# A change to a kernel

A Trainium2 kernel in raw Bass for eight cores. Each change is traced through the code before it is run; then its result is given, and at the end why.

## The inputs

From the reference program:

~~~python
D_MODEL = 1024
BATCH = 16
SEQ = 4096
DEPTH = 1
GRID_W = 64
CTX_LEN = 256
POOL_WIDTH = 512
POOL_WINDOWS = (2, 4, 8, 16)
POOL_GROUPS = len(POOL_WINDOWS)
POOL_GC = POOL_WIDTH // POOL_GROUPS
N_HEADS = 16
N_KV_HEADS = 4
GROUP = N_HEADS // N_KV_HEADS
HEAD_DIM = 64
ATTN_WIDTH = N_HEADS * HEAD_DIM
KV_WIDTH = N_KV_HEADS * HEAD_DIM
WINDOW = 128
Q_BLOCK = 128
ROPE_BASE = 10000.0
ROPE_AXIS_DIM = HEAD_DIM // 2
EPS = 1e-6
NEG_INF = -1e30
SPLITS = (POOL_WIDTH, POOL_WIDTH, ATTN_WIDTH, KV_WIDTH, KV_WIDTH, ATTN_WIDTH, 2 * D_MODEL)
IN_WIDTH = POOL_WIDTH * 2 + ATTN_WIDTH * 2 + KV_WIDTH * 2 + 2 * D_MODEL
K_OFF = 2 * POOL_WIDTH + ATTN_WIDTH
V_OFF = K_OFF + KV_WIDTH
kernel_name = "hybrid_pool_window_gqa_dit_block"
def setup_inputs(seed: int = 0) -> dict:
    key = jax.random.key(seed)
    ks = jax.random.split(key, 16)
    f32 = jnp.float32
    nrm = lambda k, shp, s: jax.random.normal(k, shp, f32) * s
    return {
        "x": nrm(ks[0], (BATCH, SEQ, D_MODEL), 1.0),
        "c": nrm(ks[1], (BATCH, D_MODEL), 1.0),
        "ctx": nrm(ks[2], (BATCH, CTX_LEN, D_MODEL), 1.0),
        "c_ctx": nrm(ks[3], (D_MODEL,), 1.0),
        "w_mod": nrm(ks[4], (DEPTH, D_MODEL, 3 * D_MODEL), 0.5 * D_MODEL ** -0.5),
        "b_mod": nrm(ks[5], (DEPTH, 3 * D_MODEL), 0.02),
        "norm_pre_g": 1.0 + nrm(ks[6], (DEPTH, D_MODEL), 0.05),
        "norm_post_g": 1.0 + nrm(ks[7], (DEPTH, D_MODEL), 0.05),
        "w_in": nrm(ks[8], (DEPTH, D_MODEL, IN_WIDTH), D_MODEL ** -0.5),
        "pool_w": nrm(ks[9], (DEPTH, POOL_GROUPS, POOL_GC, POOL_GC), POOL_GC ** -0.5),
        "pool_scale": 0.5 + nrm(ks[10], (DEPTH, POOL_WIDTH), 0.1),
        "sink": nrm(ks[11], (DEPTH, N_HEADS), 0.5),
        "w_branch_a": nrm(ks[12], (DEPTH, POOL_WIDTH, D_MODEL), POOL_WIDTH ** -0.5),
        "w_branch_b": nrm(ks[13], (DEPTH, ATTN_WIDTH, D_MODEL), ATTN_WIDTH ** -0.5),
        "w_out": nrm(ks[14], (DEPTH, D_MODEL, D_MODEL), D_MODEL ** -0.5),
    }
~~~

## The kernel

This version passes the check below. Parts that the changes do not touch are left out, as marked.

~~~python
import numpy as np
from contextlib import ExitStack
import concourse.bass as bass
import concourse.mybir as mybir
from concourse.ap import AP
from concourse.bass_utils import run_bass_kernel_spmd
F32 = mybir.dt.float32
BF16 = mybir.dt.bfloat16
AF = mybir.ActivationFunctionType
ALU = mybir.AluOpType
D = 1024
NCORES = 8
BPC = 2
CTX = 256
# ... lines 15 to 17 left out
POOL_WINDOWS = (2, 4, 8, 16)
# ... lines 19 to 40 left out
def mask_tables():
# ... lines 42 to 45 left out
    m[:, 0:128] = np.where(np.where(lo, p <= q, q <= p), BIG, 0.0)
    m[:, 128:192] = np.where(lo & (q[:, 0:64] <= p), BIG, 0.0)
# ... lines 48 to 54 stand in the diff
k_mul q_mul msk_dn va_dn gb_dn ga_dn den_dn rec_dn yb_dn gA_dn gB_dn o_gn o_ev o_st n_ss md_dn ya_p ya_dn
sc_dn row_dn fin_dn end_dn wp_dn mdc_dn foldV_cp gt_dn ybT_cp
mh_dn sc0_dn sel_dn id_dn one_dn k_cmb q_cmb pl_op mg_dn n_rs o_rs xe_dn
c_ld bm_ld gp_ld sk_ld ed_ld gr_ld ps_ld pw_ld mk_ld xw_ld
wm0_ld wm1_ld wm2_ld wm3_ld wm4_ld wm5_ld
w0_ld w2_ld w3_ld w4_ld w5_ld w6_ld w7_ld w8_ld w9_ld w10_ld wa_ld wb_ld wo_ld
st0_ld st1_ld st2_ld st3_ld x0_ld x1_ld rope_ld rope1_ld rope2_ld
xr_ld gg_ld ggs_st y_st yl_st hT_tr ybT_tr mgT_tr
""".split()
def build_program(L):
    NT = L // 128
    TT = BPC * NT
    NR, NV, NH, NS = 4, 3, 4, 4
# ... lines 68 to 92 left out
    def view(t, off, dims):
        a = t[:]
        return AP(a.tensor, a.offset + off, [[a.ap[0][0], 128]] + [list(d) for d in dims])
    def pview(t, p0, pn, off, dims):
        a = t[p0:p0 + pn]
        return AP(a.tensor, a.offset + off, [[a.ap[0][0], pn]] + [list(d) for d in dims])
# ... lines 99 to 104 left out
    with es:
        S = {n: es.enter_context(nc.semaphore(n)) for n in SEMS}
        def sb(name, shape, dt):
            return es.enter_context(nc.sbuf_tensor("s_" + name, list(shape), dt))
        W = sb("W", [128, NWB, 8, 512], BF16)
# ... lines 110 to 121 left out
        kTc = [sb(f"kTc{i}", [128, 2, CTX], BF16) for i in range(2)]
# ... lines 123 to 127 left out
        hT = [sb(f"hT{i}", [128, 8, 128], BF16) for i in range(NH)]
        qT = [sb(f"qT{i}", [128, 2, 4, 128], BF16) for i in range(2)]
        scr = [sb(f"scr{i}", [128, 512], F32) for i in range(NS)]
        ub = sb("ub", [128, 512], F32)
        kTo = sb("kTo", [128, 2, 128], BF16)
        kTp = sb("kTp", [128, NV, 2, 128], BF16)
# ... lines 134 to 137 left out
        sA = sb("sA", [128, 4, 142], F32)
        sB = sb("sB", [128, 3, 140], F32)
        ttmp = sb("ttmp", [128, 512], BF16)
        Gb = sb("Gb", [128, D], BF16)
        Ga = sb("Ga", [128, 512], BF16)
        Tm = [sb(f"Tm{i}", [128, 512], BF16) for i in range(2)]
        PT = sb("PT", [128, 5, 4, 512], BF16)
        ya = sb("ya", [128, 512], BF16)
# ... lines 146 to 148 left out
        mg = sb("mg", [128, D], BF16)
        mgT = sb("mgT", [128, 8, 128], BF16)
        small = sb("small", [128, 48], F32)
        pb = [es.enter_context(nc.psum_tensor(f"pb{i}", [128, 512], F32)) for i in range(8)]
        pbT = [t[:].bitcast(BF16) for t in pb]
# ... lines 154 to 157 left out
        STAGE = [f32_at(PT, 2048, [[1, D]]), f32_at(PT, 3072, [[1, D]]), f32_at(Wa, 0, [[1, D]]), f32_at(Wa, 1024, [[1, D]])]
        WM = [f32_at(wmf[0], 0, [[512, 8], [1, 512]]), f32_at(wmf[1], 0, [[512, 8], [1, 512]]),
              f32_at(W, 7 * 2048, [[512, 8], [1, 512]]), f32_at(W, 9 * 2048, [[512, 8], [1, 512]])]
        WM += WM[:2]
        def rope_at(t, x, n):
            if t in (1, 2):
                return f32_at(mgT, (t - 1) * 256 + x * 128, [[0, n], [1, 128]])
            return f32_at(ropet, x * 128, [[0, n], [1, 128]])
        def xpv(off, g0, ng, n):
# ... lines 167 to 182 stand in the diff
        def ends(t):
            return t % NT == 0, t % NT == NT - 1
        def pl_cnt(t):
            return 4 * (t + 1) + sum(4 for u in range(t + 1) if u % NT in (0, NT - 1))
# ... lines 187 to 190 left out
        def xe_cnt(t):
            return sum((1 if u % NR == NR - 1 and (u + 1) % NT else 0) + (1 if u % NR == 0 else 0) for u in range(t + 1))
        def pe_program(pe):
            def tok(out, h, blk, c0, n):
                for k in range(8):
                    ins = pe.matmul(out=out, lhsT=h[:, k, :], rhs=W[:, blk, k, c0:c0 + n], start=(k == 0), stop=(k == 7))
                return ins
            def feat(bank, h, blk, nch, first=None):
                for c in range(nch):
                    for k in range(8):
                        if first is not None and c == 0:
                            pe.wait_ge(S["md_dn"], first + k + 1)
                        ins = pe.matmul(out=bank[:, c * 128:(c + 1) * 128], lhsT=W[:, blk, k, c * 128:(c + 1) * 128], rhs=h[:, k, :], start=(k == 0), stop=(k == 7))
                return ins
            def turn(out, src, ks=range(8)):
                for k in ks:
                    ins = pe.transpose(out=out[:, k * 128:(k + 1) * 128], in_=src[:, k * 128:(k + 1) * 128], identity=ident[:])
                return ins
            def mod_mm(blk):
                bank = pb[BMOD[blk] if blk < 4 else BGATE[blk - 4]]
                for k in range(8):
                    for j in range(4):
                        ins = pe.matmul(out=bank[32 * j:32 * j + 32, 0:128], lhsT=sc[:, k * 32:(k + 1) * 32], rhs=WM[blk][:, k, j * 128:(j + 1) * 128],
# ... lines 214 to 228 left out
            def kv(t):
# ... lines 230 to 232 left out
                bank = pb[bkv(t)]
                feat(bank, h, 0, 2, first=8 * t if t < 2 else None)
                tok(bank[:, 256:512], h, 0, 256, 256).then_inc(S["kv_mm"], 1)
            def xa(t):
                feat(pb[bxa(t)], hT[t % NH], 1, 4).then_inc(S["xa_mm"], 1)
            def q(t, i):
                feat(pb[bq(t, i)], hT[t % NH], 2 + i, 4).then_inc(S["q_mm"], 1)
# ... lines 240 to 243 left out
            def gm(t, i):
                tok(pb[BGM[i]][:], hT[t % NH], 7 + i, 0, 512).then_inc(S["gm_mm"], 1)
            def A(t, rd):
                if rd == 0:
                    pe.wait_ge(S["ya_dn"], t + 1)
                for k in range(4):
                    ins = pe.matmul(out=pb[ba(t, rd)][:], lhsT=ya[:, k * 128:(k + 1) * 128], rhs=Wa[:, k, rd * 512:(rd + 1) * 512], start=(k == 0), stop=(k == 3))
                ins.then_inc(S["A_mm"], 1)
            def B(t, rd):
                if rd == 0 and t < FRONT:
                    pe.wait_ge(S["ybT_cp"], t + 1)
                elif rd == 0:
                    pe.wait_ge(S["ybT_tr"], 16 * (t - FRONT + 1))
                for k in range(8):
                    ins = pe.matmul(out=pb[BB[rd]][:], lhsT=ybT[:, k, :], rhs=Wb[:, k, rd * 512:(rd + 1) * 512], start=(k == 0), stop=(k == 7))
                ins.then_inc(S["B_mm"], 1)
            def out(t, nb, bank, src):
                for k in range(8):
                    ins = pe.matmul(out=pb[bank][:], lhsT=src[:, k, :], rhs=Wo[:, k, nb * 512:(nb + 1) * 512], start=(k == 0), stop=(k == 7))
                ins.then_inc(S["o_mm"], 1)
            def scores(p, v):
                first, last = ends(p)
# ... lines 266 to 296 stand in the diff
                for r in range(4):
                    for v in range(5):
                        ins = pe.matmul(out=bank[:, r * 128:r * 128 + 65], lhsT=PT[:, v, g, r * 128:(r + 1) * 128], rhs=vals[v], start=(v == 0), stop=(v == 4))
                ins.then_inc(S["pv_mm"], 1)
# ... lines 301 to 327 left out
            for k in range(8):
# ... lines 329 to 344 left out
                for g in range(4):
                    ins = pe.matmul(out=pb[BFOLD[k]][:, g * 128:(g + 1) * 128], lhsT=view(PT, g * 1024 + k * 128, [[1, 128]]), rhs=mg[:, g * 128:(g + 1) * 128],
# ... lines 347 to 362 left out
            pe.wait_ge(S["trf_cp"], 5)
            mod_mm(4).then_inc(S["gate_mm"], 1)
# ... lines 365 to 372 stand in the diff
            pe.wait_ge(S["w5_ld"], 16)
            gb(0, 1)
            for p in range(TT):
# ... lines 376 to 387 stand in the diff
                        pe.wait_ge(S["mgT_cp"], p - 1)
                    if p <= 2 and p + 1 < TT:
# ... lines 390 to 417 stand in the diff
                    else:
# ... lines 419 to 477 stand in the diff
                pv(p, 1)
# ... lines 479 to 507 stand in the diff
                        pe.wait_ge(S["md_dn"], 8 * 4)
                    pe.wait_ge(S["mg_dn"], 2 * p)
# ... lines 510 to 544 stand in the diff
            def n_sc(n, src):
                act.wait_ge(S["n_rs"], n + 1)
                act.activation(out=xsb[:], in_=src, func=AF.Copy, scale=small[:, 2:3]).then_inc(S["n_sc"], 1)
            def turn_front(i, dst):
                act.wait_ge(S["trf_mm"], i + 1)
                act.activation(out=AP(dst.tensor, dst.offset, [list(dst.ap[0]), [1, D]]), in_=pbT[BTRF[i]], func=AF.Copy).then_inc(S["trf_cp"], 1)
            def ctx_kv(i, b, j):
                act.wait_ge(S["ctx_mm"], i + 1)
# ... lines 553 to 559 stand in the diff
                if t >= 4:
# ... lines 561 to 573 stand in the diff
                act.wait_ge(S["gb_mm"], 2 * t + i + 1)
                if i == 1:
                    act.wait_ge(S["gb_dn"], 2 * t + 1)
                elif t >= 1:
                    act.wait_ge(S["ga_dn"], t)
                tanh(ttmp[:], BGB[i]).then_inc(S["gb_th"], 1)
            def gm(t, i):
                act.wait_ge(S["gm_mm"], 4 * t + i + 1)
                if i >= 2:
                    act.wait_ge(S["gA_dn"] if i == 2 else S["gB_dn"], 2 * t + 1)
                elif t >= 1:
                    act.wait_ge(S["gA_dn"] if i == 0 else S["gB_dn"], 2 * t)
                tanh(Tm[i % 2][:], BGM[i]).then_inc(S["gm_th"], 1)
            def o_sq(t, nb, bank):
                act.wait_ge(S["o_mm"], 2 * t + nb + 1)
                if nb == 0:
                    act.wait_ge(S["gb_dn"], 2 * min(t + 2, TT - 1) + 2)
                    if t >= 1:
                        act.wait_ge(S["o_st"], t)
                act.wait_ge(S["o_sq"], 2 * t + nb) if t or nb else None
                act.activation(out=ttmp[:], in_=pb[bank][:], func=AF.Square, accum_out=small[:, 3 + nb:4 + nb]).then_inc(S["o_sq"], 1)
# ... lines 595 to 625 left out
            xa(0)
# ... lines 627 to 635 left out
            for p in range(TT):
# ... lines 637 to 659 stand in the diff
                    if t - 1 > FRONT:
                        act.wait_ge(S["hT_tr"], 16 * (t - 1 - FRONT))
                    elif t > 2:
                        act.wait_ge(S["trx_mm"], t - 2)
# ... lines 664 to 670 stand in the diff
                    gm(p - 1, 2)
                    if p > 1:
                        gm(p - 1, 3)
                act.wait_ge(S["ga_mm"], p + 1)
                act.wait_ge(S["gb_dn"], 2 * p + 2)
                if O:
                    act.wait_ge(S["o_sq"], 2 * (p - 1))
                tanh(ttmp[:], BGA).then_inc(S["ga_th"], 1)
                if P:
                    act.wait_ge(S["ga_dn"], p + 1)
                    gb(p + 1, 0)
                if p == 1:
                    gm(0, 3)
                if p in (1, 2):
                    act.wait_ge(S["tmg_mm"], p)
                    if p == 1:
                        act.wait_ge(S["q_mul"], 12)
                    else:
                        act.wait_ge(S["o_mm"], 2)
                    act.activation(out=view(mgT, 0, [[1, 1024]]), in_=pbT[BTM], func=AF.Copy).then_inc(S["mgT_cp"], 1)
                if P:
                    gb(p + 1, 1)
            t = TT - 1
# ... lines 694 to 707 stand in the diff
                dve.tensor_scalar_add(out=small[:, 1:2], in0=small[:, 0:1], scalar1=float(D * EPS)).then_inc(S["n_ss"], 1)
            def row(blk):
# ... lines 710 to 712 left out
                dve.tensor_copy(out=scr[blk % 2][:, 0:128], in_=pb[BMOD[blk]][:, 0:128]).then_inc(S["row_dn"], 1)
            def fin(blk):
# ... lines 715 to 717 left out
                dve.tensor_tensor(out=view(xr, 304 + blk * 16, [[4, 4], [1, 4]]), in0=view(pb[BFIN[blk]], blk * 16, [[4, 4], [1, 4]]),
                                  in1=view(xr, 368 + blk * 4, [[1, 4], [0, 4]]), op=ALU.add).then_inc(S["fin_dn"], 1)
            def modulate(dst, src, j, sem, ks=range(8)):
                for k in ks:
                    dve.tensor_scalar(out=dst[:, k, :], in0=src(k), scalar1=gs[:, k * 4 + j:k * 4 + j + 1], scalar2=sh[:, k * 4 + j:k * 4 + j + 1],
                                      op0=ALU.mult, op1=ALU.add).then_inc(S[sem], 1)
            def mod_ctx(i, j):
                h = CT[j]
                dve.wait_ge(S["trf_cp"], [1, 2, 5, 6][i])
# ... lines 727 to 733 stand in the diff
                    dve.wait_ge(S["rope_ld"], 16 * max(1, t - 1))
                if t >= 1:
                    dve.wait_ge(S["q_cmb"], 2 * t)
                bank = pb[bkv(t)]
                dve.tensor_tensor(out=view(s, 0, [[128, 2], [1, 128]]), in0=view(bank, 0, [[128, 2], [1, 128]]), in1=rope_at(t, 0, 2), op=ALU.mult)
                dve.tensor_tensor(out=view(s, 256, [[128, 2], [1, 128]]), in0=view(bank, 128, [[-128, 2], [1, 128]]), in1=rope_at(t, 1, 2), op=ALU.mult).then_inc(S["k_mul"], 1)
            def qmul(t, bank, s, x):
                dve.tensor_tensor(out=view(s, 0, [[128, 4], [1, 128]]), in0=view(pb[bank], 0, [[128, 4], [1, 128]]), in1=rope_at(t, x, 4), op=ALU.mult).then_inc(S["q_mul"], 1)
            def q0(t):
                dve.wait_ge(S["q_mm"], 2 * t + 1)
                if t >= 3:
                    dve.wait_ge(S["mg_dn"], 2 * (t - 2))
                qmul(t, bq(t, 0), scr[0], 0)
                dve.wait_ge(S["k_cmb"], 4 * (t + 1))
                qmul(t, bq(t, 0), scr[1], 1)
# ... lines 749 to 754 left out
            def V_edges(p):
                first, last = ends(p)
                o = (p - 1) % NV
                prev, nxt = Vr[o], Vr[(p + 1) % NV]
# ... lines 759 to 779 left out
            def mask(v, hh, co, ci, cm, n):
                o = (v * 4 + 2 * hh) * 512
                dve.tensor_tensor(out=view(PT, o + co, [[128, 8], [1, n]]), in0=view(PT, o + ci, [[128, 8], [1, n]]),
                                  in1=view(maskb, cm, [[0, 8], [1, n]]), op=ALU.min).then_inc(S["msk_dn"], 1)
# ... lines 784 to 799 left out
            def gain(t, nb, bank, s):
                dve.wait_ge(S["o_sq"], 2 * t + nb + 1)
                if t % NT == 0 and nb == 0:
                    dve.wait_ge(S["gg_ld"], 16 * (t // NT + 1))
                if t < TT - 1 and nb == 0:
                    dve.wait_ge(S["q_cmb"], 2 * min(t + 3, TT))
                if t >= 1 and nb == 0:
                    dve.wait_ge(S["mg_dn"], 2 * t)
                dve.tensor_tensor(out=s[:], in0=pb[bank][:], in1=gg[:, nb * 512:(nb + 1) * 512], op=ALU.mult).then_inc(S["o_gn"], 1)
# ... lines 809 to 811 left out
            def o_ev(t, nb, s, dst):
                dve.scalar_tensor_tensor(out=dst[:, nb * 512:(nb + 1) * 512], in0=s[:], scalar=small[:, 6:7], in1=dst[:, nb * 512:(nb + 1) * 512],
                                         op0=ALU.mult, op1=ALU.add).then_inc(S["o_ev"], 1)
            def pv(p, g):
                dve.wait_ge(S["pv_mm"], 4 * p + g + 1)
                ob = pb[BPV[g]]
# ... lines 818 to 822 left out
                for r in range(4):
                    co = (4 * g + r) * 64
# ... lines 825 to 830 stand in the diff
                dve.wait_ge(S["gb_th"], 2 * t + i + 1)
                if t >= 1:
                    dve.wait_ge(S["yb_dn"], 4 * (t - 1) + 2 * (i + 1))
                silu(Gb[:, i * 512:(i + 1) * 512], BGB[i]).then_inc(S["gb_dn"], 1)
            def gate_row(h):
                o, s = sA[:, h, 0:128], S["gt_dn"]
# ... lines 837 to 839 left out
                dve.tensor_tensor(out=o, in0=pb[BGATE[h]][:, 0:128], in1=ub[:, h * 128:(h + 1) * 128], op=ALU.add).then_inc(s, 1)
# ... lines 841 to 867 left out
            for g in range(4):
                ins = dve.scalar_tensor_tensor(out=mg[:, g * 128:(g + 1) * 128], in0=scr[3][:, g * 128:(g + 1) * 128], scalar=-1.0 / POOL_WINDOWS[g],
# ... lines 870 to 882 left out
            n_ss(5)
            q0(0)
# ... lines 885 to 887 left out
            modulate(hT[1], lambda k: hT[1][:, k, :], 0, "md_dn")
            gate_row(0)
            gate_row(1)
            gb(0, 0)
# ... lines 892 to 927 stand in the diff
                if p == 0:
                    dve.wait_ge(S["es_dn"], 1)
                elif p > FRONT:
# ... lines 931 to 933 left out
                dve.wait_ge(S["gb_dn"], 2 * p + 2)
                for g in range(4):
                    pv(p, g)
                if G and p > 1:
                    gB(p - 1, 1)
                j = (p + 2) // NT
                if N2 and p + 2 > FRONT:
                    h = hT[(p + 2) % NH]
                    src = lambda k: h[:, k, :]
                    dve.wait_ge(S["hT_tr"], 16 * (p + 2 - FRONT))
                elif N2:
                    h = hT[(p + 2) % NH]
                    src = lambda k: pbT[BTX][:, k * 128:(k + 1) * 128]
# ... lines 947 to 953 left out
                if N2:
                    modulate(h, src, j, "md_dn", range(4, 6))
                if P:
# ... lines 957 to 959 left out
                if p < FRONT:
                    dve.wait_ge(S["tyb_mm"], p + 1)
                    dve.tensor_copy(out=view(ybT, 0, [[1, 1024]]), in_=pbT[BTY]).then_inc(S["ybT_cp"], 1)
                if N2:
# ... lines 964 to 997 stand in the diff
            o_ev(t, 1, scr[3], xs_[t % 2])
        def pool_program(pool):
            def cast(dst, src, sem):
                pool.dma_start(out=dst, in_=src).then_inc(S[sem], 16)
            def load_w(blk):
                cast(view(W, blk * 4096, [[1, 4096]]), win_d[blk], f"w{blk}_ld")
            def n_rs(n):
                pool.wait_ge(S["n_ss"], n + 1)
# ... lines 1006 to 1009 left out
            def kcomb(t):
                s = scr[1]
                if t in ONES:
                    pool.wait_ge(S["pv_mm"], 4 * (t - 1))
                    pool.memset(Vr[t % NV][:, :, 64:66], 1.0).then_inc(S["one_dn"], 1)
# ... lines 1015 to 1033 stand in the diff
                pool.tensor_tensor(out=view(qq, 512, [[1, 512]]), in0=scr[1][:], in1=scr[3][:], op=ALU.add).then_inc(S["q_cmb"], 1)
            def xedge(t):
                r = t % NR
                if r == NR - 1 and (t + 1) % NT:
                    pool.wait_ge(S["xp_cp"], t + 1)
                    if t >= 4:
                        pool.wait_ge(S["pl_op"], pl_cnt(t - 3))
                    pool.tensor_copy(out=xpv(0, 0, 4, 8), in_=xpv(NR * 128, 0, 4, 8)).then_inc(S["xe_dn"], 1)
                if r == 0:
                    if t >= 4:
                        pool.wait_ge(S["pl_op"], pl_cnt(t - 2))
                    if t % NT:
                        pool.wait_ge(S["xp_cp"], t + 1)
                        pool.tensor_copy(out=xpv(8 + NR * 128, 0, 4, 8), in_=xpv(8, 0, 4, 8)).then_inc(S["xe_dn"], 1)
                    else:
                        pool.memset(xpv(0, 0, 4, 8), 0.0).then_inc(S["xe_dn"], 1)
# ... lines 1050 to 1056 left out
            def sums(p):
                first, last = ends(p)
# ... lines 1059 to 1073 left out
                pool.tensor_tensor(out=av(0, 4, 0, 142), in0=xpv(o - 8, 0, 4, 142), in1=xpv(o - 7, 0, 4, 142), op=ALU.add).then_inc(S["pl_op"], 1)
                pool.wait_ge(S["pl_op"], n + 1)
                pool.tensor_tensor(out=bv(1, 3, 0, 140), in0=av(1, 3, 0, 140), in1=av(1, 3, 2, 140), op=ALU.add).then_inc(S["pl_op"], 1)
                pool.wait_ge(S["pl_op"], n + 2)
                pool.tensor_tensor(out=av(2, 2, 0, 136), in0=bv(2, 2, 0, 136), in1=bv(2, 2, 4, 136), op=ALU.add).then_inc(S["pl_op"], 1)
                pool.wait_ge(S["pl_op"], n + 3)
                pool.tensor_tensor(out=bv(3, 1, 0, 128), in0=av(3, 1, 0, 128), in1=av(3, 1, 8, 128), op=ALU.add).then_inc(S["pl_op"], 1)
# ... lines 1081 to 1087 left out
                        pool.tensor_tensor(out=ends_at[g], in0=ends_at[g], in1=view(edge, ((0 if first else 1) * 4 + g) * 8, [[8, 1], [1, 8]]), op=ALU.mult).then_inc(S["pl_op"], 1)
# ... lines 1089 to 1133 left out
            cast(bf_at(wmf[1], 0, [[1, 8192]]), wout_d, "wo_ld")
            for p in range(TT):
# ... lines 1136 to 1153 stand in the diff
            o_rs(TT - 2)
            o_rs(TT - 1)
        def sp_program(sp):
            def ld(dst, src, sem):
                sp.dma_start(out=dst, in_=src).then_inc(S[sem], 16)
# ... lines 1159 to 1295 left out
    for core in range(NCORES):
# ... lines 1297 to 1314 left out
~~~

## The check

Each version is built for the chip and then run in the instruction-level simulator with its race detector on. The run must end, and the outputs must be finite and agree with the reference within bounds. A version can fail by a data race, a semaphore race, a deadlock, NaN or inf, wrong values, a read of memory that it has not written, or a refusal by the build. The simulator fills memory that was never written with NaN and refuses most reads of bytes that still belong to an earlier tile.

## Change 1, to the kernel above

~~~diff
--- before.py
+++ after.py
@@ -48,7 +48,7 @@
     m[:, 192:256] = np.where(~lo & (p <= q[:, 64:128]), BIG, 0.0)
     return m
 SEMS = """
-kv_mm xa_mm q_mm sc_mm pv_mm ga_mm gb_mm gm_mm A_mm B_mm o_mm
+kv_mm xa_mm q_mm hf_mm sc_mm pv_mm ga_mm gb_mm gm_mm A_mm B_mm o_mm
 mod_mm fin_mm trf_mm ctx_mm fold_mm gate_mm trx_mm tyb_mm tmg_mm
 v_cp xp_cp ex_dn ga_th gb_th gm_th n_sq n_sc o_sq
 sc_th trf_cp es_dn ctx_cp foldA_cp mgT_cp
@@ -167,16 +167,17 @@
             return view(xp, g0 * XW + off, [[XW, ng], [1, n]])
         def khalf(t, h):
             return ((t + 1 - h) % NV) * 256 + 64 * h
-        SCB = [[0, 1, 2, 3], [6, 7, 0, 1], [5, 6, 7, 0], [3, 4, 5, 6], [1, 2, 3, 4]]
-        BKV, BGM, BA, BO, BXA, BQ, BB, BPV, BGA, BGB = 4, [5, 2, 6, 2], [2, 7], [3, 4], 1, [7, 0], [5, 4], [0, 1, 3, 0], 5, [6, 7]
-        BTX, BTY, BTM = 1, 3, 1
+        V1, V3, V2 = range(3)
+        SCB = [[0, 1, 2, 3, 4, 6], [2, 0, 7, 3, 6, 5], [7, 3, 1, 4, 5, 6]]
+        BKV, BGM, BA, BO, BXA, BQ, BB, BPV, BGA, BGB = 5, [7, 4, 7, 4], [3, 0], [1, 4], 1, [2, 0], [2, 2], [3, 1, 5, 6], 3, [5, 7]
+        BTX, BTY, BTM = 1, 0, 1
         BMOD, BFIN, BTRF, BCTX, BFOLD, BGATE = [0, 1, 4, 7], [2, 5, 0, 2], [3, 6, 1, 5, 0, 3], [3, 4, 2, 5], [6, 7, 0, 1, 2, 3, 4, 5], [0, 1]
         def bxa(t):
-            return 2 if t == 1 else 7 if t == 0 else BXA
+            return 7 if t == 0 else BXA
         def bkv(t):
             return 6 if t == 0 else BKV
         def ba(t, rd):
-            return 3 if t == TT - 1 and rd == 0 else BA[rd]
+            return BA[rd]
         def bq(t, i):
             return [1, 4][i] if t == 0 else BQ[i]
         OWN, CTX0, NEAR, FAR, CTX1 = range(5)
@@ -266,31 +267,55 @@
                 b = (p // NT) % 2
                 prev, nxt = (p if first else p - 1), (p if last else p + 1)
                 qq = qT[p % 2]
+                bank = [pb[i] for i in SCB[v]]
+                split = v == V3 and (first or last)
+                def whole(g, x):
+                    if split:
+                        for h in range(2):
+                            ins = pe.matmul(out=bank[g][64 * h:64 * h + 64, :], lhsT=pview(kTp, 32 * g, 32, khalf((nxt, prev)[h], h) + x * 128, [[1, 64]]),
+                                            rhs=pview(qq, 32 * g, 32, x * 512, [[1, 512]]), start=(x == 0), stop=(x == 1))
+                    else:
+                        if v == V1:
+                            lk = pview(kTo, 32 * g, 32, x * 128, [[1, 128]])
+                        elif v == V3:
+                            lk = pview(kTp, 32 * g, 32, khalf(nxt, 0) + x * 128, [[1, 128]])
+                        else:
+                            lk = pview(kTc[b], 32 * g, 32, x * CTX + 128, [[1, 128]])
+                        ins = pe.matmul(out=bank[g][:], lhsT=lk, rhs=pview(qq, 32 * g, 32, x * 512, [[1, 512]]), start=(x == 0), stop=(x == 1))
+                    if x == 1:
+                        ins.then_inc(S["sc_mm"], 1)
+                def half(g, x):
+                    o = bank[4 + g % 2][:, 256 * (g // 2):256 * (g // 2) + 256]
+                    if v == V3:
+                        for h in range(2):
+                            ins = pe.matmul(out=o[64 * h:64 * h + 64, :], lhsT=pview(kTp, 32 * g, 32, khalf((prev, nxt)[h], h) + x * 128, [[1, 64]]),
+                                            rhs=pview(qq, 32 * g, 32, x * 512 + 64 * h, [[128, 4], [1, 64]]), start=(x == 0), stop=(x == 1))
+                    else:
+                        ins = pe.matmul(out=o, lhsT=pview(kTc[b], 32 * g, 32, x * CTX, [[1, 128]]),
+                                        rhs=pview(qq, 32 * g, 32, x * 512 + (256 if v == V2 else 0), [[1, 256]]), start=(x == 0), stop=(x == 1))
+                    return ins
                 for x in range(2):
-                    for g in range(4):
-                        bank = pb[SCB[v][g]]
-                        halves = None
-                        if v == FAR:
-                            halves = [(khalf((prev, nxt)[h], h), 64 * h, [[128, 4], [1, 64]], 256) for h in range(2)]
-                        elif v == NEAR and (first or last):
-                            halves = [(khalf((nxt, prev)[h], h), 0, [[1, 512]], 512) for h in range(2)]
-                        if halves:
-                            for h, (ko, qo, dims, n) in enumerate(halves):
-                                ins = pe.matmul(out=bank[64 * h:64 * h + 64, 0:n], lhsT=pview(kTp, 32 * g, 32, ko + x * 128, [[1, 64]]),
-                                                rhs=pview(qq, 32 * g, 32, x * 512 + qo, dims), start=(x == 0), stop=(x == 1))
-                        else:
-                            if v == OWN:
-                                lk = pview(kTo, 32 * g, 32, x * 128, [[1, 128]])
-                            elif v == NEAR:
-                                lk = pview(kTp, 32 * g, 32, khalf(nxt, 0) + x * 128, [[1, 128]])
-                            else:
-                                lk = pview(kTc[b], 32 * g, 32, x * CTX + (v == CTX1) * 128, [[1, 128]])
-                            ins = pe.matmul(out=bank[:], lhsT=lk, rhs=pview(qq, 32 * g, 32, x * 512, [[1, 512]]), start=(x == 0), stop=(x == 1))
+                    for g in (2, 3):
+                        ins = half(g, x)
+                    if x == 1:
+                        ins.then_inc(S["hf_mm"], 1)
+                    if x == 0:
+                        for g in (0, 1):
+                            whole(g, 0)
+                for g in (0, 1):
+                    whole(g, 1)
+                for g in (2, 3):
+                    whole(g, 0)
+                for g in (2, 3):
+                    whole(g, 1)
+                pe.wait_ge(S["hf_mm"], 3 * p + v + 1)
+                for x in range(2):
+                    for g in (0, 1):
+                        ins = half(g, x)
                         if x == 1:
                             ins.then_inc(S["sc_mm"], 1)
             def pv(p, g):
                 b = (p // NT) % 2
-                pe.wait_ge(S["ex_dn"], 20 * p + 16 + g + 1)
                 bank = pb[BPV[g]]
                 vals = [pview(Vr[p % NV], 0, 128, g * 66, [[1, 65]]), pview(vc[b], 0, 128, g * 66, [[1, 65]]), pview(VA, 0, 128, g * 66, [[1, 65]]),
                         pview(Vr[(p - 1) % NV], 0, 128, g * 66, [[1, 65]]), pview(vc[b], 0, 128, (4 + g) * 66, [[1, 65]])]
@@ -365,8 +390,7 @@
             pe.wait_ge(S["wm5_ld"], 16)
             pe.wait_ge(S["q_mul"], 2)
             mod_mm(5).then_inc(S["gate_mm"], 1)
-            pe.wait_ge(S["v_cp"], 1)
-            pe.wait_ge(S["k_mul"], 1)
+            pe.wait_ge(S["ctx_cp"], 8)
             pe.wait_ge(S["w4_ld"], 16)
             gb(0, 0)
             pe.wait_ge(S["xp_cp"], 1)
@@ -376,12 +400,15 @@
                 G, O, P, N2 = p >= 1, p >= 2, p + 1 < TT, p + 2 < TT
                 if p == 0:
                     pe.wait_ge(S["gt_dn"], 4)
-                    pe.wait_ge(S["ctx_cp"], 6)
                     pe.wait_ge(S["trf_cp"], 6)
+                    pe.wait_ge(S["q_mul"], 4)
+                    pe.wait_ge(S["v_cp"], 1)
                 else:
+                    if p >= 2:
+                        pe.wait_ge(S["gB_dn"], 2 * (p - 1))
+                        pe.wait_ge(S["gm_th"], 4 * (p - 1))
                     pe.wait_ge(S["yb_dn"], 4 * p)
-                    if p >= 2:
-                        pe.wait_ge(S["gm_th"], 4 * (p - 1))
+                    pe.wait_ge(S["ga_dn"], p)
                     if p <= FRONT:
                         pe.wait_ge(S["ybT_cp"], p)
                     if p in (2, 3):
@@ -390,28 +417,35 @@
                         pe.wait_ge(S["md_dn"], 8 * (p + 2))
                 pe.wait_ge(S["q_cmb"], 2 * (p + 1))
                 pe.wait_ge(S["k_cmb"], 4 * (p + 1))
-                scores(p, OWN)
-                if P:
-                    if p == 0:
-                        pe.wait_ge(S["q_mul"], 4)
-                    elif p >= 2:
-                        pe.wait_ge(S["gB_dn"], 2 * (p - 1))
+                scores(p, V1)
+                pe.wait_ge(S["gb_dn"], 2 * p + 1)
+                if P:
                     kv(p + 1)
+                pe.wait_ge(S["gb_dn"], 2 * p + 2)
                 if G:
-                    pe.wait_ge(S["ga_dn"], p)
                     if p == 1:
                         pe.wait_ge(S["w7_ld"], 16)
                     gm(p - 1, 0)
-                pe.wait_ge(S["gb_dn"], 2 * p + 2)
-                pe.wait_ge(S["ex_dn"], 20 * p + 2)
-                if p == 0:
-                    pe.wait_ge(S["ctx_cp"], 8)
-                scores(p, CTX0)
-                if G:
-                    pe.wait_ge(S["ex_dn"], 20 * p + 3)
+                    pe.wait_ge(S["ex_dn"], 18 * p + 4)
                     if p == 1:
                         pe.wait_ge(S["wa_ld"], 16)
                     A(p - 1, 0)
+                pe.wait_ge(S["ex_dn"], 18 * p + 4)
+                if P:
+                    xa(p + 1)
+                pe.wait_ge(S["ex_dn"], 18 * p + 5)
+                if G:
+                    if p == 1:
+                        pe.wait_ge(S["w8_ld"], 16)
+                    gm(p - 1, 1)
+                pe.wait_ge(S["ex_dn"], 18 * p + 6)
+                if P:
+                    pe.wait_ge(S["v_cp"], p + 2)
+                    pe.wait_ge(S["k_cmb"], 4 * (p + 1) + 2)
+                if G:
+                    pe.wait_ge(S["gm_th"], 4 * (p - 1) + 1)
+                    pe.wait_ge(S["gA_dn"], 2 * (p - 1) + 1)
+                scores(p, V3)
                 if O:
                     if p - 2 < FRONT - 1:
                         pe.wait_ge(S["mgT_cp"], p - 1)
@@ -419,59 +453,37 @@
                         pe.wait_ge(S["mgT_tr"], 16 * (p - 2 - FRONT + 2))
                     if p == 2:
                         pe.wait_ge(S["wo_ld"], 16)
-                    pe.wait_ge(S["ex_dn"], 20 * p + 4)
+                    pe.wait_ge(S["xp_cp"], min(p + 2, TT))
                     out(p - 2, 0, BO[0], mgT)
-                    if P:
-                        pe.wait_ge(S["v_cp"], p + 2)
-                        pe.wait_ge(S["k_mul"], p + 2)
+                    pe.wait_ge(S["gm_th"], 4 * (p - 1) + 2)
                     out(p - 2, 1, BO[1], mgT)
-                if p == 0:
-                    pe.wait_ge(S["ex_dn"], 3)
-                    xa(1)
-                if P:
-                    pe.wait_ge(S["k_cmb"], 4 * (p + 1) + 2)
-                if G:
-                    pe.wait_ge(S["gm_th"], 4 * (p - 1) + 1)
-                pe.wait_ge(S["ex_dn"], 20 * p + 7)
-                scores(p, NEAR)
-                if P and p:
-                    pe.wait_ge(S["ex_dn"], 20 * p + 8)
-                    xa(p + 1)
-                if G:
-                    pe.wait_ge(S["gA_dn"], 2 * (p - 1) + 1)
-                    if p == 1:
-                        pe.wait_ge(S["w8_ld"], 16)
-                    gm(p - 1, 1)
+                if P:
+                    pe.wait_ge(S["ex_dn"], 18 * p + 7)
+                    q(p + 1, 0)
+                    pe.wait_ge(S["ex_dn"], 18 * p + 8)
+                    q(p + 1, 1)
+                pe.wait_ge(S["ex_dn"], 18 * p + 12)
                 if O:
                     pe.wait_ge(S["o_gn"], 2 * (p - 2) + 2)
-                elif P:
-                    pe.wait_ge(S["v_cp"], p + 2)
-                    pe.wait_ge(S["k_mul"], p + 2)
-                pe.wait_ge(S["ex_dn"], 20 * p + 10)
-                scores(p, FAR)
-                if P:
-                    pe.wait_ge(S["ex_dn"], 20 * p + 11)
-                    q(p + 1, 0)
-                    pe.wait_ge(S["ex_dn"], 20 * p + 12)
-                    q(p + 1, 1)
+                else:
                     pe.wait_ge(S["xp_cp"], p + 2)
-                if G:
-                    pe.wait_ge(S["gm_th"], 4 * (p - 1) + 2)
-                pe.wait_ge(S["ex_dn"], 20 * p + 14)
-                scores(p, CTX1)
-                pe.wait_ge(S["ex_dn"], 20 * p + 16)
+                    if G:
+                        pe.wait_ge(S["gm_th"], 4 * (p - 1) + 2)
+                scores(p, V2)
                 if G:
                     if p == 1:
                         pe.wait_ge(S["wb_ld"], 16)
+                    if P:
+                        pe.wait_ge(S["q_mul"], 4 * (p + 1) + 2)
                     B(p - 1, 0)
                     if p == 1:
                         pe.wait_ge(S["w9_ld"], 16)
+                    pe.wait_ge(S["ex_dn"], 18 * p + 13)
                     gm(p - 1, 2)
                     if P:
-                        pe.wait_ge(S["q_mul"], 4 * (p + 1) + 2)
+                        pe.wait_ge(S["q_mul"], 4 * (p + 1) + 4)
                     A(p - 1, 1)
-                if P:
-                    pe.wait_ge(S["q_mul"], 4 * (p + 1) + 4)
+                pe.wait_ge(S["ex_dn"], 18 * (p + 1))
                 pe.wait_ge(S["msk_dn"], 6 * (p + 1))
                 pe.wait_ge(S["va_dn"], 2 * (p + 1))
                 pv(p, 0)
@@ -479,29 +491,30 @@
                 if G and p > 1:
                     gm(p - 1, 3)
                 pv(p, 2)
-                pe.wait_ge(S["yb_dn"], 4 * p + 1)
                 pv(p, 3)
                 if G and p > 1:
+                    pe.wait_ge(S["gB_dn"], 2 * (p - 1) + 1)
                     B(p - 1, 1)
                 if N2 and p + 2 <= FRONT:
                     pe.wait_ge(S["n_sc"], p + 7)
                     pe.wait_ge(S["yb_dn"], 4 * p + 2)
                     turn(pbT[BTX], xsb).then_inc(S["trx_mm"], 1)
-                if G:
-                    pe.wait_ge(S["gB_dn"], 2 * (p - 1) + 1)
+                pe.wait_ge(S["yb_dn"], 4 * p + 1)
                 if p == 0:
                     pe.wait_ge(S["w6_ld"], 16)
                 ga(p)
                 if P:
-                    if G:
-                        pe.wait_ge(S["gm_th"], 4 * (p - 1) + 3)
+                    pe.wait_ge(S["yb_dn"], 4 * p + 3)
                     gb(p + 1, 0)
                 if p == 1:
                     pe.wait_ge(S["w10_ld"], 16)
                     gm(0, 3)
+                    pe.wait_ge(S["gB_dn"], 1)
                     B(0, 1)
                 if p < FRONT:
                     pe.wait_ge(S["yb_dn"], 4 * (p + 1))
+                    if G:
+                        pe.wait_ge(S["gA_dn"], 2 * p)
                     turn(pbT[BTY], yb).then_inc(S["tyb_mm"], 1)
                 if p in (1, 2):
                     if p == 1:
@@ -510,35 +523,36 @@
                     turn(pbT[BTM], mg).then_inc(S["tmg_mm"], 1)
                 if P:
                     if G:
-                        pe.wait_ge(S["gA_dn"], 2 * (p - 1) + 2)
+                        pe.wait_ge(S["gm_th"], 4 * (p - 1) + 3)
                     gb(p + 1, 1)
             t = TT - 1
+            pe.wait_ge(S["gm_th"], 4 * t)
+            gm(t, 0)
+            gm(t, 1)
             pe.wait_ge(S["ga_dn"], TT)
-            gm(t, 0)
-            pe.wait_ge(S["gm_th"], 4 * t)
-            gm(t, 1)
-            pe.wait_ge(S["yb_dn"], 4 * TT)
-            pe.wait_ge(S["gA_dn"], 2 * t)
             A(t, 0)
             pe.wait_ge(S["gB_dn"], 2 * t)
+            B(t, 0)
             pe.wait_ge(S["gm_th"], 4 * t + 1)
-            B(t, 0)
             gm(t, 2)
+            pe.wait_ge(S["gA_dn"], 2 * t)
             A(t, 1)
             pe.wait_ge(S["gm_th"], 4 * t + 2)
             gm(t, 3)
+            pe.wait_ge(S["gB_dn"], 2 * t + 1)
             B(t, 1)
             pe.wait_ge(S["mg_dn"], 2 * t + 1)
-            turn(pbT[0], mg, range(4)).then_inc(S["tmg_mm"], 1)
+            pe.wait_ge(S["yb_dn"], 4 * TT)
+            turn(pbT[1], mg, range(4)).then_inc(S["tmg_mm"], 1)
             pe.wait_ge(S["mgT_tr"], 16 * (t - 1 - FRONT + 2))
-            out(t - 1, 0, 3, mgT)
-            out(t - 1, 1, 1, mgT)
+            out(t - 1, 0, 6, mgT)
+            out(t - 1, 1, 3, mgT)
             pe.wait_ge(S["mg_dn"], 2 * t + 2)
             pe.wait_ge(S["mgT_cp"], 3)
-            turn(pbT[0], mg, range(4, 8)).then_inc(S["tmg_mm"], 1)
+            turn(pbT[1], mg, range(4, 8)).then_inc(S["tmg_mm"], 1)
             pe.wait_ge(S["mgT_cp"], 4)
-            out(t, 0, 5, hT[TT % NH])
-            out(t, 1, 6, hT[TT % NH])
+            out(t, 0, 7, hT[TT % NH])
+            out(t, 1, 5, hT[TT % NH])
         def act_program(act):
             def n_sq(n, src):
                 act.activation(out=xsb[:], in_=src, func=AF.Square, accum_out=small[:, 0:1]).then_inc(S["n_sq"], 1)
@@ -553,7 +567,7 @@
                 act.activation(out=vc[b][:, j, :, 0:64], in_=view(pb[BCTX[i]], 256, [[64, 4], [1, 64]]), func=AF.Copy).then_inc(S["ctx_cp"], 1)
                 act.activation(out=kTc[b][:, :, j * 128:(j + 1) * 128], in_=view(pb[BCTX[i]], 0, [[128, 2], [1, 128]]), func=AF.Copy).then_inc(S["ctx_cp"], 1)
             def v(t):
-                act.wait_ge(S["kv_mm"], t + 1)
+                act.wait_ge(S["k_mul"], t + 1)
                 act.activation(out=Vr[t % NV][:, :, 0:64], in_=view(pb[bkv(t)], 256, [[64, 4], [1, 64]]), func=AF.Copy).then_inc(S["v_cp"], 1)
             def xa(t):
                 act.wait_ge(S["xa_mm"], t + 1)
@@ -561,13 +575,17 @@
                     act.wait_ge(S["pl_op"], pl_cnt(t - 3))
                 act.activation(out=xpv(8 + (t % NR) * 128, 0, 4, 128), in_=view(pb[bxa(t)], 0, [[128, 4], [1, 128]]), func=AF.Copy).then_inc(S["xp_cp"], 1)
             def ex(p, v):
-                for g in range(4):
-                    act.wait_ge(S["sc_mm"], 20 * p + 4 * v + g + 1)
-                    bank = pb[SCB[v][g]]
-                    if v == FAR:
-                        act.activation(out=view(PT, (v * 4 + g) * 512, [[128, 4], [1, 64]]), in_=view(bank, 0, [[64, 4], [1, 64]]), func=AF.Exp, scale=0.125).then_inc(S["ex_dn"], 1)
+                n = 18 * p + 6 * v
+                for i in range(6):
+                    act.wait_ge(S["sc_mm"], n + i + 1)
+                    bank = pb[SCB[v][i]]
+                    if i < 4:
+                        dst, src = PT[:, (OWN, NEAR, CTX1)[v], i, :], bank[:]
+                    elif v == V3:
+                        dst, src = view(PT, (FAR * 4 + i - 4) * 512, [[1024, 2], [128, 4], [1, 64]]), view(bank, 0, [[256, 2], [64, 4], [1, 64]])
                     else:
-                        act.activation(out=PT[:, v, g, :], in_=bank[:], func=AF.Exp, scale=0.125).then_inc(S["ex_dn"], 1)
+                        dst, src = view(PT, (CTX0 * 4 + i - 4) * 512 + (256 if v == V2 else 0), [[1024, 2], [1, 256]]), view(bank, 0, [[256, 2], [1, 256]])
+                    act.activation(out=dst, in_=src, func=AF.Exp, scale=0.125).then_inc(S["ex_dn"], 1)
             def tanh(dst, bank):
                 return act.activation(out=dst, in_=pb[bank][:], func=AF.Tanh, scale=0.5)
             def gb(t, i):
@@ -637,23 +655,19 @@
                 G, O, P, N2 = p >= 1, p >= 2, p + 1 < TT, p + 2 < TT
                 if G:
                     act.wait_ge(S["pv_mm"], 4 * p)
-                ex(p, OWN)
+                ex(p, V1)
                 if P:
                     v(p + 1)
                 if G:
                     gm(p - 1, 0)
-                ex(p, CTX0)
+                if P:
+                    xa(p + 1)
+                if G:
+                    gm(p - 1, 1)
+                ex(p, V3)
                 if O:
                     o_sq(p - 2, 0, BO[0])
                     o_sq(p - 2, 1, BO[1])
-                if p == 0:
-                    xa(1)
-                ex(p, NEAR)
-                if P and p:
-                    xa(p + 1)
-                if G:
-                    gm(p - 1, 1)
-                ex(p, FAR)
                 if N2:
                     t = p + 2
                     act.wait_ge(S["x0_ld"] if t % 2 == 0 else S["x1_ld"], 16 * (t // 2 + 1))
@@ -664,7 +678,7 @@
                     else:
                         act.wait_ge(S["trf_mm"], 6)
                     n_sq(t + 4, xs_[t % 2][:])
-                ex(p, CTX1)
+                ex(p, V2)
                 if N2:
                     n_sc(p + 6, xs_[p % 2][:])
                 if G:
@@ -694,14 +708,14 @@
             for i in range(4):
                 gm(t, i)
             act.wait_ge(S["tmg_mm"], 3)
-            act.activation(out=view(hT[TT % NH], 0, [[1, 512]]), in_=pbT[0][:, 0:512], func=AF.Copy).then_inc(S["mgT_cp"], 1)
+            act.activation(out=view(hT[TT % NH], 0, [[1, 512]]), in_=pbT[1][:, 0:512], func=AF.Copy).then_inc(S["mgT_cp"], 1)
             act.wait_ge(S["ga_dn"], TT)
-            o_sq(t - 1, 0, 3)
+            o_sq(t - 1, 0, 6)
             act.wait_ge(S["tmg_mm"], 4)
-            act.activation(out=view(hT[TT % NH], 512, [[1, 512]]), in_=pbT[0][:, 512:1024], func=AF.Copy).then_inc(S["mgT_cp"], 1)
-            o_sq(t - 1, 1, 1)
-            o_sq(t, 0, 5)
-            o_sq(t, 1, 6)
+            act.activation(out=view(hT[TT % NH], 512, [[1, 512]]), in_=pbT[1][:, 512:1024], func=AF.Copy).then_inc(S["mgT_cp"], 1)
+            o_sq(t - 1, 1, 3)
+            o_sq(t, 0, 7)
+            o_sq(t, 1, 5)
         def dve_program(dve):
             def n_ss(n):
                 dve.wait_ge(S["n_sq"], n + 1)
@@ -727,7 +741,7 @@
                 modulate(h, lambda k: h[:, k, :], 2, "mdc_dn")
             def kmul(t):
                 s = scr[1]
-                dve.wait_ge(S["v_cp"], t + 1)
+                dve.wait_ge(S["kv_mm"], t + 1)
                 if t in (1, 2):
                     dve.wait_ge(S["rope1_ld"] if t == 1 else S["rope2_ld"], 16)
                 else:
@@ -825,6 +839,18 @@
                     ins = dve.scalar_tensor_tensor(out=yb[:, co:co + 64], in0=ob[:, r * 128:r * 128 + 64], scalar=small[:, rc + r:rc + r + 1], in1=Gb[:, co:co + 64],
                                                    op0=ALU.mult, op1=ALU.mult)
                 ins.then_inc(S["yb_dn"], 1)
+            def pooled(p):
+                dve.wait_ge(S["pl_op"], pl_cnt(p))
+                if p:
+                    dve.wait_ge(S["A_mm"], 2 * p)
+                sums = [view(sA, 7, [[1, 128]]), view(sB, 6, [[1, 128]]), view(sA, 2 * 142 + 4, [[1, 128]]), view(sB, 2 * 140, [[1, 128]])]
+                for g in range(4):
+                    ins = dve.scalar_tensor_tensor(out=ya[:, g * 128:(g + 1) * 128], in0=xpv(8 + (p % NR) * 128, g, 1, 128), scalar=float(POOL_WINDOWS[g]), in1=sums[g],
+                                                   op0=ALU.mult, op1=ALU.subtract)
+                ins.then_inc(S["ya_p"], 1)
+                dve.wait_ge(S["ya_p"], p + 1)
+                dve.wait_ge(S["ga_dn"], p + 1)
+                dve.tensor_tensor(out=ya[:], in0=ya[:], in1=Ga[:], op=ALU.mult).then_inc(S["ya_dn"], 1)
             def silu(dst, bank):
                 return dve.scalar_tensor_tensor(out=dst, in0=ttmp[:], scalar=1.0, in1=pb[bank][:], op0=ALU.add, op1=ALU.mult)
             def gb(t, i):
@@ -892,36 +918,39 @@
             gb(0, 1)
             for p in range(TT):
                 G, O, P, N2 = p >= 1, p >= 2, p + 1 < TT, p + 2 < TT
+                if G:
+                    pooled(p - 1)
                 if P:
                     kmul(p + 1)
                 V_edges(p)
                 if G:
                     gA(p - 1, 0)
+                for hh in range(2):
+                    dve.wait_ge(S["ex_dn"], 18 * p + 8 + 2 * hh)
+                    if p == 0 and hh == 0:
+                        dve.wait_ge(S["mk_ld"], 16)
+                    mask(NEAR, hh, 0, 0, 0, 128)
                 if O:
                     gain(p - 2, 0, BO[0], scr[2])
                     gain(p - 2, 1, BO[1], scr[3])
                     o_st(p - 2)
-                for hh in range(2):
-                    dve.wait_ge(S["ex_dn"], 20 * p + 10 + 2 * hh)
-                    if p == 0 and hh == 0:
-                        dve.wait_ge(S["mk_ld"], 16)
-                    mask(NEAR, hh, 0, 0, 0, 128)
+                if P:
+                    q0(p + 1)
+                if N2:
+                    n_ss(p + 6)
                 if O:
                     dve.wait_ge(S["o_rs"], p - 1)
                     dve.wait_ge(S["xr_ld"], 16 * (p - 1))
                     o_ev(p - 2, 0, scr[2], xr)
                     o_ev(p - 2, 1, scr[3], xr)
-                for hh in range(2):
-                    dve.wait_ge(S["ex_dn"], 20 * p + 14 + 2 * hh)
-                    mask(FAR, hh, 64, 0, 192, 64)
-                    dve.wait_ge(S["msk_dn"], 6 * p + 3 + 2 * hh)
-                    mask(FAR, hh, 0, 0, 128, 64)
-                if P:
-                    q0(p + 1)
-                if N2:
-                    n_ss(p + 6)
                 if P:
                     q1(p + 1)
+                dve.wait_ge(S["ex_dn"], 18 * p + 12)
+                mask(FAR, 0, 64, 0, 192, 64)
+                mask(FAR, 1, 64, 0, 192, 64)
+                dve.wait_ge(S["msk_dn"], 6 * p + 4)
+                mask(FAR, 0, 0, 0, 128, 64)
+                mask(FAR, 1, 0, 0, 128, 64)
                 if G:
                     gB(p - 1, 0)
                     gA(p - 1, 1)
@@ -964,34 +993,24 @@
                     modulate(h, src, j, "md_dn", range(6, 8))
                 if P:
                     gb(p + 1, 1)
-                dve.wait_ge(S["pl_op"], pl_cnt(p))
-                if G:
-                    dve.wait_ge(S["A_mm"], 2 * p)
-                sums = [view(sA, 7, [[1, 128]]), view(sB, 6, [[1, 128]]), view(sA, 2 * 142 + 4, [[1, 128]]), view(sB, 2 * 140, [[1, 128]])]
-                for g in range(4):
-                    ins = dve.scalar_tensor_tensor(out=ya[:, g * 128:(g + 1) * 128], in0=xpv(8 + (p % NR) * 128, g, 1, 128), scalar=float(POOL_WINDOWS[g]), in1=sums[g],
-                                                   op0=ALU.mult, op1=ALU.subtract)
-                ins.then_inc(S["ya_p"], 1)
-                dve.wait_ge(S["ya_p"], p + 1)
-                dve.wait_ge(S["ga_dn"], p + 1)
-                dve.tensor_tensor(out=ya[:], in0=ya[:], in1=Ga[:], op=ALU.mult).then_inc(S["ya_dn"], 1)
             t = TT - 1
+            pooled(t)
             gA(t, 0)
             gB(t, 0)
             gA(t, 1)
             gB(t, 1)
-            gain(t - 1, 0, 3, scr[1])
+            gain(t - 1, 0, 6, scr[1])
             dve.wait_ge(S["mg_dn"], 2 * t + 1)
-            gain(t - 1, 1, 1, scr[0])
+            gain(t - 1, 1, 3, scr[0])
             o_st(t - 1)
             dve.wait_ge(S["mg_dn"], 2 * TT)
-            gain(t, 0, 5, scr[2])
+            gain(t, 0, 7, scr[2])
             dve.wait_ge(S["o_rs"], t)
             dve.wait_ge(S["xr_ld"], 16 * t)
             o_ev(t - 1, 0, scr[1], xr)
             o_ev(t - 1, 1, scr[0], xr)
             o_st(t)
-            gain(t, 1, 6, scr[3])
+            gain(t, 1, 5, scr[3])
             dve.wait_ge(S["o_rs"], TT)
             dve.wait_ge(S["o_gn"], 2 * TT)
             o_ev(t, 0, scr[2], xs_[t % 2])
@@ -1015,19 +1034,19 @@
                 pool.wait_ge(S["k_mul"], t + 1)
                 o0, o1 = khalf(t, 0), khalf(t, 1)
                 if t >= 2:
-                    pool.wait_ge(S["sc_mm"], 20 * (t - 1))
+                    pool.wait_ge(S["sc_mm"], 18 * (t - 1))
                 for x in range(2):
                     pool.tensor_tensor(out=view(kTp, o0 + x * 128, [[o1 - o0, 2], [1, 64]]), in0=view(s, x * 128, [[64, 2], [1, 64]]),
                                        in1=view(s, 256 + x * 128, [[64, 2], [1, 64]]), op=(ALU.subtract if x == 0 else ALU.add)).then_inc(S["k_cmb"], 1)
                 if t >= 1:
-                    pool.wait_ge(S["sc_mm"], 20 * (t - 1) + 4)
+                    pool.wait_ge(S["sc_mm"], 18 * (t - 1) + 6)
                 for x in range(2):
                     pool.tensor_tensor(out=kTo[:, x, :], in0=s[:, x * 128:(x + 1) * 128], in1=s[:, 256 + x * 128:384 + x * 128],
                                        op=(ALU.subtract if x == 0 else ALU.add)).then_inc(S["k_cmb"], 1)
             def qcomb(t):
                 qq = qT[t % 2]
                 if t >= 2:
-                    pool.wait_ge(S["sc_mm"], 20 * (t - 1))
+                    pool.wait_ge(S["sc_mm"], 18 * (t - 1))
                 pool.wait_ge(S["q_mul"], 4 * t + 3)
                 pool.tensor_tensor(out=view(qq, 0, [[1, 512]]), in0=scr[0][:], in1=scr[2][:], op=ALU.subtract).then_inc(S["q_cmb"], 1)
                 pool.wait_ge(S["q_mul"], 4 * t + 4)
@@ -1136,18 +1155,16 @@
                 G, O, P, N2 = p >= 1, p >= 2, p + 1 < TT, p + 2 < TT
                 if P:
                     kcomb(p + 1)
+                    xedge(p + 1)
+                sums(p)
                 if O:
                     o_rs(p - 2)
-                if P:
-                    xedge(p + 1)
                 if N2:
                     n_rs(p + 6)
                 if P:
                     qcomb(p + 1)
                 if G:
                     merge(p - 1, 0)
-                sums(p)
-                if G:
                     merge(p - 1, 1)
             merge(TT - 1, 0)
             merge(TT - 1, 1)
~~~

### Trace

1. The diff, in order.
- SEMS gains `hf_mm`.
- The tables `SCB`, `BKV`, `BGM`, `BA`, `BO`, `BQ`, `BB`, `BPV`, `BGA`, `BGB`, `BTY` change, and `bxa` and `ba` lose special cases.
- `scores` becomes three passes, V1, V3, V2: four whole banks plus two shared banks, 6 `sc_mm` each.
- `pv` loses its `ex_dn` wait.
- PE startup waits `ctx_cp` 8; the PE loop and tail are reordered.
- ACT: `v` waits `k_mul`; `ex` is rewritten; loop and tail banks change.
- DVE: `kmul` waits `kv_mm`; `pooled` moves to the next trip; masks are reordered.
- Pool: counts go from 20 to 18 per tile; `sums` moves before `o_rs` and the merges.

2. Counts. `whole` increments `sc_mm` in the order g = 0, 1, 2, 3, then `half(0,1)` and `half(1,1)`: six per pass, 18 per tile. `ex` waits `n + i + 1` with `n = 18 * p + 6 * v` for i = 0..5, the same order. `hf_mm` rises once per pass at `half(3,1)`, and the wait is `3 * p + v + 1`: 1, 2, 3 in tile 0, 4 first in tile 1. Only PE increments it. The counts agree.

3. Do two groups in one shared bank destroy each other? Groups g and g+2 share bank `4 + g % 2`, columns 0:256 and 256:512. Group 2 runs x=0 and x=1 before group 0 begins with start. The Trainium skill's PSUM page says a first matmul clears bits of the bank, not data, so group 2's finished sum survives. The same page says different row tiles must not write one bank together. Groups 0 and 2 sit on partitions 0 and 64, and `pe.wait_ge(S["hf_mm"], 3 * p + v + 1)` separates them. Groups 2 and 3 use different banks, so the early interleaving is clear too.

4. Coverage of PT. `ex` i=4 writes `[[1024, 2], [1, 256]]`: 1024 is two groups of 512, so groups 0 and 2, matching the bank halves. V1 fills CTX0 columns 0:256, V2 adds 256. FAR is `[[1024,2],[128,4],[1,64]]` from `[[256,2],[64,4],[1,64]]`: 512 elements each side, three free dims. Columns 64:128 come from the masks. Mask counts: NEAR 6p+1 and 6p+2, FAR upper 6p+3 and 6p+4, then the in-place pair after `msk_dn` 6p+4. The final wait is 6(p+1). Every byte that `pv` reads is written, and `ex_dn` 18(p+1) stands before `pv(p, 0)`.

5. Banks in trip 0. V1 takes 0,1,2,3,4,6. Gate rows 0,1: `gt_dn` 4. q(0) on 1,4: `q_mul` 4. Context 2,3,4: `ctx_cp` 8; front transpose on 3: `trf_cp` 6. kv(0) on 6: `v_cp` 1, which now follows `k_mul` 1. `gb(0,0)` on 5 follows context bank 5 by `ctx_cp` 8; `gb(0,1)` on 7 follows xa(0) by `xp_cp` 1. Nothing is open.

6. Banks in a middle trip p.
- V1: bank 0 by `q_cmb` and earlier `gA`; 1 and 6 by `yb_dn` 4p; 2 by `gB_dn` 2(p-1); 3 by `ga_dn` p; 4 by `gm_th` 4(p-1).
- kv(p+1) on 5: `gb_dn` 2p+1. gm0 on 7: 2p+2. A0 on 3 and xa on 1: `ex_dn` 18p+4. gm1 on 4: 18p+5.
- V3 takes 2,0,7,3,6,5: 18p+6, `gm_th` for 7, `gA_dn` for 3, `v_cp` p+2 for 5.
- out takes 1 after `xp_cp` and 4 after `gm_th`. q takes 2 and 0 after 18p+7 and 18p+8.
- V2 takes 7,3,1,4,5,6 after 18p+12 and `o_gn`.
- B0 on 2 and A1 on 0 follow `q_mul` +2 and +4. pv uses 3,1,5,6 after all of V2.
- ga on 3 follows `yb_dn` 4p+1, gb on 5 follows 4p+3, gb on 7 follows `gm_th` +3.

7. Is bank 0 open when p > FRONT, where the BTY turn with its `gA_dn` wait no longer runs? A(p-2,1) is read by `gA(p-2, 1)` in DVE trip p-1. PE waits `gB_dn` 2(p-1), set by `gB(p-2, 1)`, later on the DVE queue, and `yb_dn` 4p, later still. The skill's PSUM page calls the VectorE queue strict FIFO. The order is carried indirectly, but carried.

8. The kv bank is read by two engines. Formerly v then kmul, now `dve.wait_ge(S["kv_mm"], t + 1)` and `act.wait_ge(S["k_mul"], t + 1)`. The second kmul instruction increments, so ACT never meets DVE in the bank. The removed PE `k_mul` waits are implied by `v_cp`. In kv(p+1)'s trip, ACT's v waits on DVE's kmul, which needs `pooled(p-1)` and `q_cmb` 2(p+1), both fed by trip p-1. No cycle.

9. Does moving `pooled` deadlock? At trip p DVE waits `pl_cnt(p-1)` (Pool trip p-1, needing xa(p) from ACT trip p-1), `A_mm` 2(p-1) and `ga_dn` p, all earlier. PE's A(p-1,0) then gets `ya_dn` p. Pool's `sums(p)` overwrites sA after `kcomb(p+1)`, whose `k_mul` p+2 wait follows `pooled(p-1)` on DVE. That closes the reuse for P; for the last trip the deciding lines 1059 to 1073 are left out. The xp slot of tile p-3 is rewritten by xa(p+1) long after `pooled(p-3)` in trip p-2.

10. Loop order across engines. PE: V1, kv, gm0, A0, xa, gm1, V3, out, q, V2. ACT: V1, v, gm0, xa, gm1, V3, o_sq, n_sq, V2; same order. DVE's gain follows the NEAR masks (18p+10), before V2. `n_ss` precedes `o_ev`, and Pool does `o_rs` then `n_rs`. `q1` follows `o_ev`, which reads scr[2] and scr[3]. A1 waits for `q1`, while DVE's `gB`/`gA` come later. No loop.

11. Key reuse. `kcomb(p+1)` writes kTo after `sc_mm` 18p+6, the end of V1, its only reader. kTp and qT wait 18p, the end of tile p-1. V3 waits `k_cmb` 4(p+1)+2 for the next tile's halves.

12. Tail. gm on 7 and 4 after `gm_th` 4t; A on 3 after `ga_dn`; B on 2 after `gB_dn` 2t; turn on 1, out(t-1) on 6 and 3 after `yb_dn` 4TT and `mg_dn` 2t+1; out(t) on 7 and 5 after `mg_dn` 2t+2. ACT and DVE use the same 6,3,7,5.

13. Startup order. `gb(0,0)` now needs `ctx_cp` 8, and v(0) needs kmul(0). PE's context matmuls must precede this point, since the printed lines from there on hold none. Whether ACT does `ctx_kv(3)` before its `gb(0,0)`, and where DVE puts kmul(0), is in left-out lines 595 to 635 and 870 to 882.

14. Weighing: no fault is shown on the printed lines. The riskiest new access is the shared bank of two row tiles, closed by the `hf_mm` wait. The residual risk is a startup deadlock through unseen order. The forecast is a pass.

Verdict before the run: it passes the check (chance of passing: 77 in 100).

### Result

The version passed the check. It also gave the right result on a Trainium2 chip.

## Why change 1 passed

A near version failed with a data race:

~~~text
PsumBankConflict: PSUM bank conflict (core 0): PE WRITE(pb4) and the earlier PE WRITE(pb4) both use PSUM bank 4, partitions 0-31, and nothing orders them: the earlier instruction is PE instruction #513 and engine PE is only synchronized with PE instructions through #492. PSUM collision: two Tensor Engine matmuls from different row tiles (stationary operands at SBUF partitions 64 and 0, tiling mode 32x128) write the same PSUM bank quadrant (partitions 0-127 and 0-127) without ordering. The PE array runs different row tiles of one tiling mode concurrently; on trn2 this is NRT error 1004 (PSUM_COLLISION) at 4 or more fp32 columns per matmul and silently wrong sums at 1-2 columns.
[cut]
~~~

From that version to this one:

~~~diff
--- before.py
+++ after.py
@@ -49,5 +49,5 @@
     return m
 SEMS = """
-kv_mm xa_mm q_mm sc_mm pv_mm ga_mm gb_mm gm_mm A_mm B_mm o_mm
+kv_mm xa_mm q_mm hf_mm sc_mm pv_mm ga_mm gb_mm gm_mm A_mm B_mm o_mm
 mod_mm fin_mm trf_mm ctx_mm fold_mm gate_mm trx_mm tyb_mm tmg_mm
 v_cp xp_cp ex_dn ga_th gb_th gm_th n_sq n_sc o_sq
@@ -297,5 +297,7 @@
                 for x in range(2):
                     for g in (2, 3):
-                        half(g, x)
+                        ins = half(g, x)
+                    if x == 1:
+                        ins.then_inc(S["hf_mm"], 1)
                     if x == 0:
                         for g in (0, 1):
@@ -307,4 +309,5 @@
                 for g in (2, 3):
                     whole(g, 1)
+                pe.wait_ge(S["hf_mm"], 3 * p + v + 1)
                 for x in range(2):
                     for g in (0, 1):
~~~

The new risk is two score groups sharing one bank. In pass V1, `bank[4 + g % 2]` puts groups 2 and 0 in `pb4`, with keys at partitions 64 and 0 (`32 * g`): different row tiles. In the kernel before the change each group of a pass had its own bank.

The near version lacked `ins.then_inc(S["hf_mm"], 1)` and `pe.wait_ge(S["hf_mm"], 3 * p + v + 1)`. Its message gives `pb4`, stationary partitions 64 and 0, tiling mode 32x128. Only `half(2, x)` and the later `half(0, x)` of V1 fit; the tile is not named. Seven matmuls stood between `half(2, 1)` and `half(0, 0)`, yet issue order did not count.

The deciding rule is in the message and on the skill's PSUM page: row tiles of one tiling mode run concurrently, so software must order their writes to one PSUM bank quadrant. Here the wait holds PE until `half(3, 1)`, queued after `half(2, 1)`, has completed. Each pass adds one count, so the thresholds in tile 0 are 1, 2 and 3.

Group 0's start clears written-bits over the bank, but group 2 is finished and its data stay. The passing version also gave the right result on the chip; the near version on a chip is not run.

The trace in hindsight. The forecast was right. Step 3 decided it: it found the shared bank, the row tiles at partitions 0 and 64, and the `hf_mm` wait that the near version lacked. Step 2's thresholds recount correctly. Step 7 has one detail wrong: in a DVE trip the four `pv(p, g)` calls stand before `gB(p - 1, 1)`, so `yb_dn` 4p is reached before `gB_dn` 2(p-1), not "later still". Both follow `gA(p-2, 1)` on the DVE queue, so its conclusion holds. Step 6 credits bank 1 to `yb_dn` 4p alone; in early trips the printed `md_dn` and `mgT_cp` waits guard the transposes there as well. Steps 9 and 13 rested on left-out lines: the Pool waits in `sums`, and the startup order of ACT and DVE. The pass settles both doubts for this version: no startup deadlock occurred and no race was reported on `sA` in the last trip.

To carry over. When a change packs matmul groups of one tiling mode, whose stationary operands start at different 32-row partitions, into the same quadrants of one PSUM bank, look for a wait or an explicit drain that covers the earlier group's completion before the later group's first write; place in the PE queue is not enough.
